# Final gain vector moved into idle FF columns, a seventh weight slot, rearranged first-tile norms and last-tile output, and DMA transposes for late attention tiles

A Trainium2 kernel in raw Bass for eight cores, reviewed for correctness before it was run.

## The reference

~~~python
import jax, jax.numpy as jnp
from jax import lax
import numpy as np
D_MODEL = 2048
BATCH = 8
SEQ = 4096
DEPTH = 1
DEC_BATCH = 16
DEC_SEQ = 64
PAST_LEN = 1024
CHUNK = 64
SGU_CHUNK = 128
SGU_WIDTH = 1024
SGU_GROUPS = 4
SGU_GDIM = SGU_WIDTH // SGU_GROUPS
POOL_WIDTH = 1024
POOL_WINDOWS = (2, 4, 8, 16)
POOL_GROUPS = len(POOL_WINDOWS)
POOL_GDIM = POOL_WIDTH // POOL_GROUPS
POOL_STATE = max(POOL_WINDOWS) - 1
N_MEM = 256
MEM_HEADS = 4
MEM_HDIM = 256
MEM_WIDTH = MEM_HEADS * MEM_HDIM
N_BRANCH = 3
D_FF = 5632
EPS = 1e-6
OFF_U = 0
OFF_V = SGU_WIDTH
OFF_B = 2 * SGU_WIDTH
OFF_Q = OFF_B + POOL_WIDTH
OFF_G = OFF_Q + MEM_WIDTH
IN_COLS = OFF_G + N_BRANCH * D_MODEL
kernel_name = 'gated_sgu_pool_memxattn_streaming_step'
def rmsnorm(x, g):
    xf = x.astype(jnp.float32)
    y = xf * lax.rsqrt(jnp.mean(xf * xf, axis=-1, keepdims=True) + EPS)
    return (y * g.astype(jnp.float32)).astype(x.dtype)
def spatial_gating(u, v, w_s, b_s, g_v, chunk_len):
    bsz, length, _ = v.shape
    n = length // chunk_len
    vn = rmsnorm(v, g_v).reshape(bsz, n, chunk_len, SGU_GROUPS, SGU_GDIM)
    idx = jnp.arange(chunk_len)
    mask = (idx[None, :] // CHUNK) <= (idx[:, None] // CHUNK)
    ws = jnp.where(mask[None], w_s[:, :chunk_len, :chunk_len], jnp.zeros((), w_s.dtype))
    mixed = jnp.einsum('gij,bnjgd->bnigd', ws, vn)
    mixed = mixed + jnp.transpose(b_s[:, :chunk_len])[None, None, :, :, None]
    return u * mixed.reshape(bsz, length, SGU_WIDTH)
def multiscale_pool(xb, prefix, pos0, w_pool, pool_scale):
    bsz, length, _ = xb.shape
    xp = jnp.concatenate([prefix.astype(xb.dtype), xb], axis=1)
    cs = jnp.cumsum(xp.astype(jnp.float32), axis=1)
    cs = jnp.concatenate([jnp.zeros((bsz, 1, POOL_WIDTH), jnp.float32), cs], axis=1)
    pos = pos0 + jnp.arange(length)
    xf = xb.astype(jnp.float32)
    outs = []
    for g, w in enumerate(POOL_WINDOWS):
        lo, hi = g * POOL_GDIM, (g + 1) * POOL_GDIM
        s = cs[:, POOL_STATE + 1:, lo:hi] - cs[:, POOL_STATE + 1 - w:POOL_STATE + 1 - w + length, lo:hi]
        cnt = jnp.minimum(pos + 1, w).astype(jnp.float32)
        pooled = s / cnt[None, :, None] - xf[..., lo:hi]
        outs.append(jnp.einsum('blc,cd->bld', pooled, w_pool[g].astype(jnp.float32)))
    out = jnp.concatenate(outs, axis=-1) * pool_scale.astype(jnp.float32)
    return out.astype(xb.dtype), xp[:, -POOL_STATE:]
def mem_kv(mem, g_mem, w_mk, w_mv):
    bsz = mem.shape[0]
    mn = rmsnorm(mem, g_mem)
    k = (mn @ w_mk).reshape(bsz, N_MEM, MEM_HEADS, MEM_HDIM)
    v = (mn @ w_mv).reshape(bsz, N_MEM, MEM_HEADS, MEM_HDIM)
    return k, v
def mem_attend(q, k, v):
    bsz, length, _ = q.shape
    qh = q.reshape(bsz, length, MEM_HEADS, MEM_HDIM)
    s = jnp.einsum('blhd,bmhd->bhlm', qh, k).astype(jnp.float32) * (MEM_HDIM ** -0.5)
    p = jax.nn.softmax(s, axis=-1).astype(v.dtype)
    o = jnp.einsum('bhlm,bmhd->blhd', p, v)
    return o.reshape(bsz, length, MEM_WIDTH)
def block(x, pool_prefix, pos0, mem_k, mem_v, chunk_len,
          g_mix, w_in, b_gate, g_sgu_v, w_sgu, b_sgu, w_pool, pool_scale,
          w_pa, w_pb, w_pc, w_o, g_ffn, w_ff_gate, w_ff_up, w_ff_down):
    bsz, length, _ = x.shape
    h = rmsnorm(x, g_mix)
    z = h @ w_in
    uv = jax.nn.gelu(z[..., OFF_U:OFF_B])
    u, v = uv[..., :SGU_WIDTH], uv[..., SGU_WIDTH:]
    xb = z[..., OFF_B:OFF_Q]
    q = z[..., OFF_Q:OFF_G]
    gates = jax.nn.sigmoid(z[..., OFF_G:] + b_gate).reshape(bsz, length, N_BRANCH, D_MODEL)
    ya = spatial_gating(u, v, w_sgu, b_sgu, g_sgu_v, chunk_len) @ w_pa
    pooled, new_pool = multiscale_pool(xb, pool_prefix, pos0, w_pool, pool_scale)
    yb = pooled @ w_pb
    yc = mem_attend(q, mem_k, mem_v) @ w_pc
    merged = gates[:, :, 0] * ya + gates[:, :, 1] * yb + gates[:, :, 2] * yc
    x = x + merged @ w_o
    hf = rmsnorm(x, g_ffn)
    x = x + (jax.nn.silu(hf @ w_ff_gate) * (hf @ w_ff_up)) @ w_ff_down
    return x, new_pool, v
def setup_inputs(seed: int = 0) -> dict:
    key = jax.random.key(seed)
    ks = jax.random.split(key, 32)
    f32 = jnp.float32
    def nrm(k, shape, scale=1.0):
        return jax.random.normal(k, shape, f32) * scale
    def gain(k, shape):
        return 1.0 + 0.05 * jax.random.normal(k, shape, f32)
    return {
        'x_prompt': nrm(ks[0], (BATCH, SEQ, D_MODEL)),
        'x_sample': nrm(ks[1], (DEC_BATCH, DEC_SEQ, D_MODEL)),
        'mem_prompt': nrm(ks[2], (BATCH, N_MEM, D_MODEL)),
        'state_pool': nrm(ks[3], (DEPTH, DEC_BATCH, POOL_STATE, POOL_WIDTH)),
        'cache_mem_k': nrm(ks[4], (DEPTH, DEC_BATCH, N_MEM, MEM_HEADS, MEM_HDIM)),
        'cache_mem_v': nrm(ks[5], (DEPTH, DEC_BATCH, N_MEM, MEM_HEADS, MEM_HDIM)),
        'g_mix': gain(ks[6], (DEPTH, D_MODEL)),
        'w_in': nrm(ks[7], (DEPTH, D_MODEL, IN_COLS), D_MODEL ** -0.5),
        'b_gate': nrm(ks[8], (DEPTH, N_BRANCH * D_MODEL), 0.02),
        'g_sgu_v': gain(ks[9], (DEPTH, SGU_WIDTH)),
        'w_sgu': nrm(ks[10], (DEPTH, SGU_GROUPS, SGU_CHUNK, SGU_CHUNK), SGU_CHUNK ** -0.5),
        'b_sgu': gain(ks[11], (DEPTH, SGU_GROUPS, SGU_CHUNK)),
        'w_pool': nrm(ks[12], (DEPTH, POOL_GROUPS, POOL_GDIM, POOL_GDIM), POOL_GDIM ** -0.5),
        'pool_scale': gain(ks[13], (DEPTH, POOL_WIDTH)),
        'g_mem': gain(ks[14], (DEPTH, D_MODEL)),
        'w_mk': nrm(ks[15], (DEPTH, D_MODEL, MEM_WIDTH), D_MODEL ** -0.5),
        'w_mv': nrm(ks[16], (DEPTH, D_MODEL, MEM_WIDTH), D_MODEL ** -0.5),
        'w_pa': nrm(ks[17], (DEPTH, SGU_WIDTH, D_MODEL), SGU_WIDTH ** -0.5),
        'w_pb': nrm(ks[18], (DEPTH, POOL_WIDTH, D_MODEL), POOL_WIDTH ** -0.5),
        'w_pc': nrm(ks[19], (DEPTH, MEM_WIDTH, D_MODEL), MEM_WIDTH ** -0.5),
        'w_o': nrm(ks[20], (DEPTH, D_MODEL, D_MODEL), D_MODEL ** -0.5),
        'g_ffn': gain(ks[21], (DEPTH, D_MODEL)),
        'w_ff_gate': nrm(ks[22], (DEPTH, D_MODEL, D_FF), D_MODEL ** -0.5),
        'w_ff_up': nrm(ks[23], (DEPTH, D_MODEL, D_FF), D_MODEL ** -0.5),
        'w_ff_down': nrm(ks[24], (DEPTH, D_FF, D_MODEL), D_FF ** -0.5),
        'g_final': gain(ks[25], (D_MODEL,)),
    }
def reference(x_prompt, x_sample, mem_prompt, state_pool, cache_mem_k, cache_mem_v,
              g_mix, w_in, b_gate, g_sgu_v, w_sgu, b_sgu, w_pool, pool_scale,
              g_mem, w_mk, w_mv, w_pa, w_pb, w_pc, w_o,
              g_ffn, w_ff_gate, w_ff_up, w_ff_down, g_final):
    xp, xs = x_prompt, x_sample
    dec_seq = x_sample.shape[1]
    pool_p, pool_s, mk_p, mv_p, v_s = [], [], [], [], []
    for l in range(DEPTH):
        lw = (g_mix[l], w_in[l], b_gate[l], g_sgu_v[l], w_sgu[l], b_sgu[l], w_pool[l], pool_scale[l],
              w_pa[l], w_pb[l], w_pc[l], w_o[l], g_ffn[l], w_ff_gate[l], w_ff_up[l], w_ff_down[l])
        mk, mv = mem_kv(mem_prompt, g_mem[l], w_mk[l], w_mv[l])
        zero_prefix = jnp.zeros((xp.shape[0], POOL_STATE, POOL_WIDTH), xp.dtype)
        xp, np_pool, _ = block(xp, zero_prefix, 0, mk, mv, SGU_CHUNK, *lw)
        pool_p.append(np_pool)
        mk_p.append(mk)
        mv_p.append(mv)
        xs, ns_pool, vrows = block(xs, state_pool[l], PAST_LEN, cache_mem_k[l], cache_mem_v[l], dec_seq, *lw)
        pool_s.append(ns_pool)
        v_s.append(vrows)
    y_prompt = rmsnorm(xp, g_final)
    y_sample = rmsnorm(xs, g_final)
    return (y_prompt, y_sample, jnp.stack(pool_p), jnp.stack(pool_s),
            jnp.stack(mk_p), jnp.stack(mv_p), jnp.stack(v_s))
~~~

## The kernel before

This version passed the check below.

Parts that the change does not touch are left out, as marked.

~~~python
import collections
import numpy as np
import concourse.bass as bass
import concourse.mybir as mybir
from concourse.bass_utils import run_bass_kernel_spmd
F32 = mybir.dt.float32
BF16 = mybir.dt.bfloat16
AF = mybir.ActivationFunctionType
ALU = mybir.AluOpType
AX = mybir.AxisListType
D = 2048
SEQ = 4096
NCORE = 8
SGUW = 1024
POOLW = 1024
MEMW = 1024
NMEM = 256
DFF = 5632
INC = 10240
OFF_U, OFF_V, OFF_B, OFF_Q, OFF_G = 0, 1024, 2048, 3072, 4096
EPS = 1e-6
WINS = (2, 4, 8, 16)
PST = 15
NFC = DFF // 128
ENGS = ("pe", "act", "dve", "pool", "sp")
# ... lines 26 to 38 left out
class Prog:
# ... lines 40 to 98 left out
    def emit(self):
        nc = self.nc
        sems = {}
        for e in ("pe", "act", "dve", "pool"):
            sems[("eng", e)] = nc.alloc_semaphore("s_" + e)
        for k in self.dma_keys:
            sems[("dma", k)] = nc.alloc_semaphore("d_" + str(k))
# ... lines 106 to 159 left out
C_GMIX, C_GFFN, C_BG, C_PSC, C_GV, C_GMEM, NCOLV = 0, 16, 32, 80, 88, 96, 112
TM = 512
# ... lines 162 to 169 left out
S_PRO, S_V, S_WO, S_RF, S_FD, S_RY, S_MX, S_SM, S_MEM, NST = 0, 16, 24, 40, 44, 60, 64, 72, 80, 96
def build_program(plan=None):
# ... lines 172 to 174 left out
    P = Prog(nc)
    ntiles = len(plan)
    def din(name, shape, dt=F32):
        return nc.dram_tensor(name, list(shape), dt, kind="ExternalInput").ap()
    def dout(name, shape):
        return nc.dram_tensor(name, list(shape), F32, kind="ExternalOutput").ap()
    def dscr(name, shape):
        return nc.dram_tensor(name, list(shape), BF16, kind="Internal").ap()
# ... lines 183 to 207 left out
    ys = dout("ys", [128, D])
    npool_p = dout("npool_p", [PST, POOLW])
    npool_s = dout("npool_s", [2 * PST, POOLW])
    mk_o = dout("mk_o", [NMEM, MEMW])
    mv_o = dout("mv_o", [NMEM, MEMW])
    sv_o = dout("sv_o", [128, SGUW])
    NBLK = 128
    WBP = dscr("wbp", [NBLK, 128, 4096])
    blk = {}
    sb = nc.alloc_sbuf_tensor
    X = sb("x32", [128, 4, D], F32)
    hT = sb("hT", [128, 16, TM], BF16)
    big = sb("big", [128, NFC * TM], BF16)
    FF = sb("FF", [128, 16 * TM], BF16)
    NSLOT = 6
    wring = [sb("wr%d" % i, [128, 4096], BF16) for i in range(NSLOT)]
    gtb = [sb("gt%d" % i, [128, TM], F32) for i in range(4)]
    t2 = sb("t2", [128, TM], F32)
    pb = sb("pb", [128, 2, 1024], BF16)
    junk = sb("junk", [128, 512], BF16)
    xbf = [sb("xbf%d" % i, [128, 512], BF16) for i in range(3)]
    Rbc = sb("rbc", [128, TM], F32)
    ones = sb("ones", [128, 128], F32)
    colv = sb("colv_s", [128, NCOLV], F32)
    ident = sb("ident", [128, 128], F32)
    identb = sb("identb", [128, 128], BF16)
    wsT32 = sb("wsT32", [128, 512], F32)
    wsT32s = sb("wsT32s", [128, 512], F32)
    bsT = sb("bsT", [128, 4, 128], F32)
    bsTs = sb("bsTs", [128, 4, 128], F32)
    wpool = sb("wpool_s", [128, 4, 2, 256], BF16)
    gfin = sb("gfin_s", [128, D], F32)
    kT0 = sb("kT", [128, 8, 256], BF16)
    Vb0 = sb("Vb", [128, 2, 1024], BF16)
    prev = sb("prev", [128, 8, 3 * PST], F32)
    invc = sb("invc", [128, 4, 16], F32)
    st = sb("stats", [128, NST], F32)
    bigf = big[:].bitcast(F32)
    FFf = FF[:].bitcast(F32)
    xn = pb[:].rearrange("p a b -> p (a b)")
    def Br(lo, hi):
        return ["B%d" % g for g in range(lo // 128, (hi + 127) // 128)]
    def Fr(lo, hi):
        return ["F%d" % g for g in range(lo // 128, (hi + 127) // 128)]
    def stc(lo, n=1):
        return ["st%d" % j for j in range(lo, lo + n)]
    NB = 8
    banks = [nc.alloc_psum_tensor("ps%d" % i, [128, 512], F32) for i in range(NB)]
# ... lines 256 to 270 left out
    WB_PASS = (2, 4, 3, 1, 4, 3, 2, 4, 0, 3, 4, 1, 3, 2, 4, 3)
    def wb_pass(n):
        return WB_PASS[n % 16]
    def wload(name, r0, nk, c0, ncol=512):
        assert nk * ncol <= 4096
        flush_wb(3)
# ... lines 277 to 302 left out
        return view, ws
    def wload2(name, c0):
        return [wload(name, 0, 8, c0), wload(name, 1024, 8, c0)]
    P.op("pool", lambda e: e.memset(ident[:], 0.0), writes=["ident"])
# ... lines 307 to 313 left out
    def xsrc_ap(sub):
        return xs if sub[0] == "s" else xp[sub[1]:sub[1] + 128, :]
    def ydst_ap(sub):
        return ys if sub[0] == "s" else yp[sub[1]:sub[1] + 128, :]
    def stage_load(t, s):
# ... lines 319 to 330 left out
    def norm_rows(*a, **k):
        norm_pre(*a, **k)
        norm_tr(*a, **k)
    def norm_pre(src, src_res, col, gcol, dstT, dst_res, s, xn=xn, xn_res=(["pb0"], ["pb1"])):
        P.op("act", lambda e: e.activation(out=xn, in_=src, func=AF.Square,
                                           accum_out=st[:, col:col + 1]),
             reads=src_res, writes=xn_res[0] + xn_res[1] + stc(col))
        r_chain(col, 1, D)
        P.op("dve", lambda e: e.tensor_scalar(out=xn, in0=src, scalar1=st[:, col:col + 1], scalar2=None,
                                              op0=ALU.mult),
             reads=src_res + stc(col), writes=xn_res[0] + xn_res[1])
    def norm_tr(src, src_res, col, gcol, dstT, dst_res, s, xn=xn, xn_res=(["pb0"], ["pb1"])):
        for half in range(2):
            tb, tbr = tbank()
            def tr(e, half=half, tb=tb):
                r = []
                for k in range(8):
# ... lines 348 to 359 left out
            free(tbr)
    def hres(half, s):
        return ["h%d_%d" % (2 * half, s), "h%d_%d" % (2 * half + 1, s)]
    def pro_sub(t, s):
# ... lines 364 to 376 left out
        norm_rows(FFf[:, j * D:(j + 1) * D], Fr(j * 4096, j * 4096 + 4096), S_PRO + s, C_GMIX, hT, hres, s)
    P.op("act", lambda e: e.dma_start(out=colv[:], in_=colv_d), writes=["colv"], dma_key="c0")
    def first_x(eng, s):
        P.op(eng, lambda e: e.dma_start(out=X[:, s, :], in_=xsrc_ap(plan[0][s])),
             writes=["x%d" % s], dma_key="xf%d" % s)
    first_x("sp", 0)
    P.op("act", lambda e: e.activation(out=junk[:, 0:128], in_=ones[:], func=AF.Square),
         reads=["ones"], writes=["junk"])
    early = {"V": [wload("w_in", 0, 8, OFF_V)]}
    first_x("pool", 1)
    early["V"].append(wload("w_in", 1024, 8, OFF_V))
    for s in range(2, len(plan[0])):
        first_x("pool", s)
    def first_norm(f, s):
        xo = 11648 + 2048 * (s % 2)
        f(X[:, s, :], ["x%d" % s], S_PRO + s, C_GMIX, hT, hres, s,
          xn=big[:, xo:xo + 2048], xn_res=(Br(xo, xo + 1024), Br(xo + 1024, xo + 2048)))
    first_norm(norm_pre, 0)
    for s in range(len(plan[0])):
        if s + 1 < len(plan[0]):
            first_norm(norm_pre, s + 1)
        first_norm(norm_tr, s)
    def sgu_consts():
        P.op("act", lambda e: e.dma_start(out=wsT32[:], in_=wsT_d.rearrange("p g i -> p (g i)")),
             writes=["wsT32"], dma_key="c1")
        P.op("act", lambda e: e.dma_start(out=bsT[:].rearrange("p g i -> p (g i)"),
                                          in_=bsgu_d.partition_broadcast(128)),
             writes=["bsT"], dma_key="c2")
    def mask_ws(e):
        v = wsT32[:].rearrange("p (g i) -> p g i", g=4)
        return e.memset(v[64:128, :, 0:64], 0.0)
# ... lines 408 to 410 left out
        b = e.dma_start(out=v[64:128, :, 64:128], in_=wsT_d[0:64, :, 0:64])
        return [a, b]
    def sample_consts():
        P.op("dve", lambda e: e.memset(wsT32s[:], 0.0), writes=["wsT32s"])
        P.op("act", lambda e: e.dma_start(out=bsTs[:].rearrange("p g i -> p (g i)"),
                                          in_=bsgus_d.partition_broadcast(128)),
             writes=["bsTs"], dma_key="c3")
    def sample_consts2():
        P.op("act", ld_wss, writes=["wsT32s"], dma_key="c5", ndma=2)
    def mem_load(s):
        P.op("act", lambda e: e.dma_start(out=gfin[:], in_=mem[s * 128:(s + 1) * 128, :]),
             writes=["gfin"], dma_key="c4")
    def gfin_load():
        P.op("act", lambda e: e.dma_start(out=gfin[:], in_=gfin_d.partition_broadcast(128)),
             writes=["gfin"], dma_key="c4")
    def load_wpool():
        P.op("pool", lambda e: e.dma_start(
            out=wpool[:].rearrange("p g k c -> p (g k) c"),
            in_=wpool_d.rearrange("g (k p) c -> p (g k) c", p=128)),
            writes=["wpool"], dma_key="c6")
    def late_consts():
        def mk_inv(e):
            r = []
            for g, w in enumerate(WINS):
                for t in range(16):
                    r.append(e.memset(invc[:, g, t:t + 1], 1.0 / min(t + 1, w)))
# ... lines 437 to 439 left out
        P.op("dve", lambda e: e.memset(prev[:], 0.0), writes=["prev"])
    out_ops = []
    def k_transposes(src, src_res, dst, dst_res):
        for mc in range(2):
            tb, tbr = tbank()
            def tr(e, mc=mc, tb=tb):
# ... lines 446 to 449 left out
                return r
            P.op("pe", tr, reads=src_res + ["identb"], writes=[tbr])
            P.op("dve", (lambda mc, tb: lambda e: e.tensor_copy(
                out=dst[:, :, mc * 128:(mc + 1) * 128],
                in_=tb[:].rearrange("p (c m) -> p c m", c=8)))(mc, tb),
                reads=[tbr], writes=dst_res)
            free(tbr)
    HM = (big[:, 20480:22528].rearrange("p (k m) -> p k m", k=8),
          pb[:].rearrange("p a b -> p (a b)").rearrange("p (k m) -> p k m", k=8))
    HMr = (Br(20480, 22528), ["pb0", "pb1"])
    def mem_norm(f, s):
        xo = 11648
        f(gfin[:], ["gfin"], S_MEM + s, C_GMEM, HM, (lambda half, s: HMr[half]), s,
          xn=big[:, xo:xo + 2048], xn_res=(Br(xo, xo + 1024), Br(xo + 1024, xo + 2048)))
    def mem_phase():
        for wi, (wname, dst) in enumerate((("w_mk", mk_o), ("w_mv", mv_o))):
            for cg in range(2):
                ws = wload2(wname, cg * 512)
                for s in range(2):
                    bk, br = bank()
                    for h2 in range(2):
                        wv, wr = ws[h2]
                        def f(e, s=s, wv=wv, bk=bk, h2=h2):
                            return [e.matmul(bk[:, :], lhsT=HM[h2][:, k, s * 128:(s + 1) * 128],
                                             rhs=wv[:, k, :], start=(h2 == 0 and k == 0),
                                             stop=(h2 == 1 and k == 7)) for k in range(8)]
                        P.op("pe", f, reads=[wr] + HMr[h2], writes=[br])
                    if wi == 1 and cg == 0 and s == 0:
                        k_transposes(Vb0, ["Vb0"], kT0[:], ["kT0"])
                    gi = cnt["x"] % 2
                    cnt["x"] += 1
                    g, gr = gtb[gi], "gt%d" % gi
                    P.op("act", (lambda g, bk: lambda e: e.activation(out=g[:], in_=bk[:, :], func=AF.Identity))(g, bk),
                         reads=[br], writes=[gr])
                    free(br)
                    out_ops.append(P.op("sp", (lambda dst, s, cg, g: lambda e: e.dma_start(
                        out=dst[s * 128:(s + 1) * 128, cg * 512:(cg + 1) * 512], in_=g[:]))(dst, s, cg, g),
                        reads=[gr], dma_key="mo%d" % gi))
                    P.op("dve", (lambda s, cg, g: lambda e: e.tensor_copy(
                        out=Vb0[:, s, cg * 512:(cg + 1) * 512], in_=g[:]))(s, cg, g),
                        reads=[gr], writes=["Vb0"])
    def final_chain(t):
        nsub = len(plan[t])
        P.op("dve", lambda e: e.tensor_reduce(
            out=st[:, S_RY:S_RY + nsub], in_=st[:, S_FD:S_FD + 4 * nsub].rearrange("p (s c) -> p s c", c=4),
            axis=AX.X, op=ALU.add), reads=stc(S_FD, 4 * nsub), writes=stc(S_RY, nsub))
        r_chain(S_RY, nsub, D)
    def last_out(s, n):
        rs = stc(S_RY + s)
        P.op("dve", lambda e: e.tensor_reduce(
            out=st[:, S_RY + s:S_RY + s + 1], in_=st[:, S_FD + 4 * s:S_FD + 4 * s + 4],
            axis=AX.X, op=ALU.add), reads=stc(S_FD + 4 * s, 4), writes=rs)
        r_chain(S_RY + s, 1, D)
        w = D // n
        for i in range(n):
            P.op("dve", (lambda i: lambda e: e.scalar_tensor_tensor(
                out=X[:, s, i * w:(i + 1) * w], in0=X[:, s, i * w:(i + 1) * w],
                scalar=st[:, S_RY + s:S_RY + s + 1], in1=gfin[:, i * w:(i + 1) * w],
                op0=ALU.mult, op1=ALU.mult))(i),
                reads=["x%d" % s, "gfin"] + rs, writes=["yl%d_%d" % (s, i)])
            out_ops.append(P.op(("sp", "act")[i % 2], (lambda i: lambda e: e.dma_start(
                out=ydst_ap(plan[-1][s])[:, i * w:(i + 1) * w], in_=X[:, s, i * w:(i + 1) * w]))(i),
                reads=["yl%d_%d" % (s, i)], dma_key="yl%d_%d" % (s, i)))
    def final_out(t, s):
        P.op("dve", lambda e: e.scalar_tensor_tensor(
            out=X[:, s, :], in0=X[:, s, :], scalar=st[:, S_RY + s:S_RY + s + 1], in1=gfin[:],
            op0=ALU.mult, op1=ALU.mult),
            reads=["x%d" % s, "gfin"] + stc(S_RY + s), writes=["x%d" % s])
        yq.append(lambda: out_ops.append(P.op(
            "act", lambda e: e.dma_start(out=ydst_ap(plan[t][s]), in_=X[:, s, :]),
            reads=["x%d" % s], dma_key="yo%d" % s)))
    yq = []
    def x_load(t):
        for s, sub in enumerate(plan[t]):
            P.op("act", (lambda s, sub: lambda e: e.dma_start(out=X[:, s, :], in_=xsrc_ap(sub)))(s, sub),
                 writes=["x%d" % s], dma_key="xr%d" % s)
    def pool_out(c0, nrows, dst, key):
        stage, sres = FFf[0:32, 3072:4096], Fr(6144, 8192)
        for half in range(2):
            bk, br = bank()
            def trp(e, half=half, bk=bk):
                r = []
                for c in range(4):
                    cc = half * 4 + c
                    r.append(e.transpose(out=bk[0:nrows, c * 128:(c + 1) * 128], in_=prev[:, cc, c0:c0 + nrows],
                                         identity=ident[:]))
# ... lines 536 to 543 left out
    def tile(t):
        subs = plan[t]
        nsub = len(subs)
        T = nsub * 128
# ... lines 548 to 554 left out
        TP = np_ * 128
# ... lines 556 to 577 left out
        L = b0
# ... lines 579 to 586 left out
        o_xb = [temp(LXe) for _ in range(3)]
        o_pt = [temp(LXe) for _ in range(4)]
        assert off[0] <= 32 * T, (off[0], T)
        wsTs = big[:, o_ws:o_ws + nsub * 512].rearrange("p (s c) -> p s c", s=nsub)
        ws_res = [Br(o_ws + s * 512, o_ws + s * 512 + 512) for s in range(nsub)]
        v32 = [(bigf[:, o // 2:o // 2 + 512], Br(o, o + 1024)) for o in o_v]
        xbc = [(bigf[:, o // 2:o // 2 + L], Br(o, o + LXe)) for o in o_xb]
        ptb = [(bigf[:, o // 2:o // 2 + L], Br(o, o + LXe)) for o in o_pt]
        kv_view = [(kT0[:], ["kT0"], Vb0[:], ["Vb0"])]
        spl, spl_res = FFf[0:32, 3072:4096], Fr(6144, 8192)
        if has_s:
            assert last and T == 384
            x3 = X[:, 3, :].bitcast(BF16)
            kTs = [x3[:, i * 2048:(i + 1) * 2048].rearrange("p (c m) -> p c m", c=8) for i in range(2)]
            vo = 44 * T
            Vbs = [big[:, vo + i * 2048:vo + (i + 1) * 2048].rearrange("p (c f) -> p c f", c=2) for i in range(2)]
            vres = [Br(vo + i * 2048, vo + (i + 1) * 2048) for i in range(2)]
            P.op("sp", lambda e: e.dma_start(out=spl[0:2 * PST, :], in_=spool), writes=spl_res, dma_key="c7")
            for i in range(2):
                P.op("pool", (lambda i: lambda e: e.dma_start(
                    out=Vbs[i], in_=cv[i].rearrange("(c p) f -> p c f", p=128)))(i),
                    writes=vres[i], dma_key="vl%d" % i)
            for i in range(2):
                kv_view.append((kTs[i], ["x3"], Vbs[i], vres[i]))
        def load_ks(i):
            P.op("pool", lambda e: e.dma_start(out=pb[:], in_=ck[i].rearrange("(c p) f -> p c f", p=128)),
                 writes=["pb0", "pb1"], dma_key="kl")
        def tr_ks(i):
            k_transposes(pb, ["pb0", "pb1"], kTs[i], ["x3"])
        def s_prev():
            for half in range(2):
                bk, br = bank()
                def trp(e, half=half, bk=bk):
                    r = []
                    for c in range(4):
                        cc = half * 4 + c
                        r.append(e.transpose(out=bk[:, c * 32:c * 32 + 2 * PST],
                                             in_=spl[0:2 * PST, cc * 128:(cc + 1) * 128],
                                             identity=ident[0:2 * PST, 0:2 * PST]))
                    return r
                P.op("pe", trp, reads=spl_res + ["ident"], writes=[br])
                P.op("dve", (lambda half, bk: lambda e: e.tensor_copy(
                    out=prev[:, half * 4:half * 4 + 4, PST:3 * PST],
                    in_=bk[:, 0:128].rearrange("p (c t) -> p c t", c=4)[:, :, 0:2 * PST]))(half, bk),
                    reads=[br], writes=["prev"])
                free(br)
        agrp = [(s * 128, 128, 0) for s in range(np_)]
        if has_s:
            agrp += [(TP, 64, 1), (TP + 64, 64, 2)]
        kvr = []
        if TP:
            kvr.append((0, TP, 0))
        if has_s:
            kvr += [(TP, 64, 1), (TP + 64, 64, 2)]
        def mm16(ws, ccol, k0=0, k1=16, bkr=None):
            bk, br = bkr if bkr is not None else bank()
            for h2 in range(2):
                a, b = max(k0, h2 * 8), min(k1, h2 * 8 + 8)
                if a >= b:
                    continue
                wv, wr = ws[h2]
                def f(e, wv=wv, a=a, b=b, h2=h2):
                    return [e.matmul(bk[:, 0:T], lhsT=wv[:, k - h2 * 8, ccol:ccol + 128], rhs=hT[:, k, 0:T],
                                     start=(k == 0), stop=(k == 15)) for k in range(a, b)]
                P.op("pe", f, reads=[wr] + hk(a, b), writes=[br])
            return bk, br
        vb = 8 * T
        def vcols(s, lo, hi):
            return vb + s * 1024 + lo, vb + s * 1024 + hi
        if not first:
            final_chain(t - 1)
        if has_s:
            load_ks(0)
        if t == 5:
            sample_consts()
        for cg in range(2):
            if has_s and cg == 1:
                tr_ks(0)
                load_ks(1)
            ws = early.pop("V") if "V" in early else wload2("w_in", OFF_V + cg * 512)
            for s in range(nsub):
                bk, br = bank()
                for h2 in range(2):
                    wv, wr = ws[h2]
                    def f(e, s=s, wv=wv, bk=bk, h2=h2):
                        return [e.matmul(bk[:, :], lhsT=hT[:, h2 * 8 + k, s * 128:(s + 1) * 128],
                                         rhs=wv[:, k, :], start=(h2 == 0 and k == 0),
                                         stop=(h2 == 1 and k == 7)) for k in range(8)]
                    P.op("pe", f, reads=[wr] + hk(h2 * 8, h2 * 8 + 8, [s]), writes=[br])
                v_, vr = v32[cnt["v"] % 2]
                cnt["v"] += 1
                P.op("act", (lambda bk, v_: lambda e: e.activation(out=v_, in_=bk[:, :], func=AF.Gelu_apprx_tanh))(bk, v_),
                     reads=[br], writes=vr)
                free(br)
                if kinds[s] == "s":
                    out_ops.append(P.op("act", (lambda cg, v_: lambda e: e.dma_start(
                        out=sv_o[:, cg * 512:(cg + 1) * 512], in_=v_))(cg, v_),
                        reads=vr, dma_key="svo"))
                c_ = S_V + cg * 4 + s
                P.op("act", (lambda v_, c_: lambda e: e.activation(
                    out=junk[:], in_=v_, func=AF.Square, accum_out=st[:, c_:c_ + 1]))(v_, c_),
                    reads=vr, writes=["junk"] + stc(c_))
                if first and (cg, s) == (0, 1):
                    sgu_consts()
                if first and (cg, s) == (1, 1):
                    mem_load(0)
                lo, hi = vcols(s, cg * 512, cg * 512 + 512)
                P.op("dve", (lambda lo, hi, v_: lambda e: e.tensor_copy(out=FF[:, lo:hi], in_=v_))(lo, hi, v_),
                     reads=vr, writes=Fr(lo, hi))
        if has_s:
            s_prev()
        if t == 5:
            sample_consts2()
        if first:
            late_consts()
        P.op("dve", lambda e: e.tensor_tensor(out=st[:, S_V:S_V + nsub], in0=st[:, S_V:S_V + nsub],
                                              in1=st[:, S_V + 4:S_V + 4 + nsub], op=ALU.add),
             reads=stc(S_V, 8), writes=stc(S_V, nsub))
        r_chain(S_V, nsub, SGUW)
        for s in range(nsub):
            wsrc = wsT32s if kinds[s] == "s" else wsT32
            P.op("dve", (lambda s, wsrc: lambda e: e.tensor_scalar(
                out=wsTs[:, s, :], in0=wsrc[:], scalar1=st[:, S_V + s:S_V + s + 1], scalar2=None,
# ... lines 710 to 712 left out
        F2r = lambda c: Bs(32 + c)
        def b_chunk(c, ws):
            g = c // 2
            w = WINS[g]
# ... lines 717 to 748 left out
            def fin(e):
                return [e.scalar_tensor_tensor(
                    out=F2(c)[:, pc0:pc0 + nt], in0=sres[:, sb0 + PST:sb0 + PST + nt],
                    scalar=1.0 / w, in1=xb[:, sb0 + PST:sb0 + PST + nt],
                    op0=ALU.mult, op1=ALU.subtract) for (sb0, nt, pc0, pv0) in segs]
            P.op("dve", fin, reads=pAr + pBr + xbr, writes=F2r(c))
            if first:
                P.op("dve", lambda e: e.tensor_tensor(
                    out=t2[:, 0:PST], in0=sres[:, PST:2 * PST], in1=invc[:, g, 0:PST], op=ALU.mult),
                    reads=pAr + pBr + ["invc"], writes=["t2"])
                P.op("dve", lambda e: e.tensor_tensor(
                    out=F2(c)[:, 0:PST], in0=t2[:, 0:PST], in1=xb[:, PST:2 * PST], op=ALU.subtract),
                    reads=["t2"] + xbr, writes=F2r(c))
        for ci, c in enumerate((4, 5, 6, 7, 0, 1, 2, 3)):
            if c % 4 == 0:
                ws = wload2("w_in", OFF_B + c * 128)
            b_chunk(c, ws)
            if yq:
                yq.pop(0)()
            if not first and ci % 4 == 3:
                final_out(t - 1, ci // 4)
            if has_s and ci == 2:
                tr_ks(1)
        def sgu(fc):
            g = fc // 2
            bk, br = bank()
            def f(e):
                return [e.matmul(bk[:, s * 128:(s + 1) * 128],
                                 lhsT=FF[:, vb + s * 1024 + fc * 128:vb + s * 1024 + (fc + 1) * 128],
                                 rhs=wsTs[:, s, g * 128:(g + 1) * 128], start=True, stop=True)
                        for s in range(nsub)]
            vr = [r for s in range(nsub) for r in Fr(vb + s * 1024 + fc * 128, vb + s * 1024 + (fc + 1) * 128)]
            P.op("pe", f, reads=vr + [r for s in range(nsub) for r in ws_res[s]], writes=[br])
            def comb(e):
                r = []
# ... lines 784 to 800 left out
        for fc in range(8):
            if fc % 4 == 0:
                ws = wload2("w_in", OFF_U + fc * 128)
            bk, br = mm16(ws, (fc % 4) * 128)
            P.op("act", (lambda fc, bk: lambda e: e.activation(out=Fv(fc), in_=bk[:, 0:T], func=AF.Gelu_apprx_tanh))(fc, bk),
                 reads=[br], writes=Fs(fc))
            free(br)
            if yq:
                yq.pop(0)()
            sgu(fc)
            if first and fc == 1:
                mem_norm(norm_pre, 0)
            if first and fc == 4:
                mem_norm(norm_tr, 0)
                mem_load(1)
            if not first and fc % 4 == 3 and 2 + fc // 4 < len(plan[t - 1]):
                final_out(t - 1, 2 + fc // 4)
        if last:
            po = pool_out(0, PST, npool_p, "npo_p")
        if first:
            load_wpool()
        for c in range(8):
            if c % 4 == 0:
                ws = wload2("w_in", OFF_Q + c * 128)
            bk, br = mm16(ws, (c % 4) * 128)
            P.op("act", (lambda c, bk: lambda e: e.activation(
                out=Fv(8 + c), in_=bk[:, 0:T], func=AF.Identity, scale=0.0625))(c, bk),
                reads=[br], writes=Fs(8 + c))
            free(br)
            if yq:
                yq.pop(0)()
            if c == 2 and last:
                po()
            if c == 2 and first:
                mem_norm(norm_pre, 1)
            if c == 5 and first:
                mem_norm(norm_tr, 1)
                gfin_load()
        if last:
            po = pool_out(PST, 2 * PST, npool_s, "npo_s")
        def Fcols(c, c0, tn):
            return Fr(c * T + c0, c * T + c0 + tn)
        def att_scores(j):
            c0, tn, kvi = agrp[j]
            kTv, kTr, _, _ = kv_view[kvi]
            pbv, pbr = pb[:, j % 2, :], "pb%d" % (j % 2)
            mxc, smc = S_MX + 4 * (j % 2), S_SM + 4 * (j % 2)
            bb = [bank(), bank()]
            def sc(e):
                r = []
                for h in range(4):
                    for dc in range(2):
                        r.append(e.matmul(bb[h // 2][0][0:tn, (h % 2) * 256:(h % 2 + 1) * 256],
                                          lhsT=FF[:, (8 + h * 2 + dc) * T + c0:(8 + h * 2 + dc) * T + c0 + tn],
                                          rhs=kTv[:, h * 2 + dc, :], start=(dc == 0), stop=(dc == 1)))
                return r
# ... lines 857 to 866 left out
            def ex(e):
                return [e.activation(out=pbv[0:tn, h * 256:(h + 1) * 256],
                                     in_=bb[h // 2][0][0:tn, (h % 2) * 256:(h % 2 + 1) * 256], func=AF.Exp,
                                     bias=st[0:tn, mxc + h:mxc + h + 1], accum_out=st[0:tn, smc + h:smc + h + 1])
                        for h in range(4)]
            P.op("act", ex, reads=[bb[0][1], bb[1][1]] + stc(mxc, 4), writes=[pbr] + stc(smc, 4))
            free(bb[0][1])
            free(bb[1][1])
            P.op("dve", lambda e: e.reciprocal(out=st[0:tn, smc:smc + 4], in_=st[0:tn, smc:smc + 4]),
                 reads=stc(smc, 4), writes=stc(smc, 4))
            def nrm(e):
                return [e.tensor_scalar(out=pbv[0:tn, h * 256:(h + 1) * 256], in0=pbv[0:tn, h * 256:(h + 1) * 256],
                                        scalar1=st[0:tn, smc + h:smc + h + 1], scalar2=None, op0=ALU.mult)
                        for h in range(4)]
            P.op("dve", nrm, reads=[pbr] + stc(smc, 4), writes=[pbr])
        def att_tr(j):
            c0, tn, kvi = agrp[j]
            pbv, pbr = pb[:, j % 2, :], "pb%d" % (j % 2)
            tb, tbr = tbank()
            def trp(e):
                return [e.transpose(out=tb[:, jj * 128:jj * 128 + tn], in_=pbv[0:tn, jj * 128:(jj + 1) * 128],
                                    identity=identb[0:tn, 0:tn]) for jj in range(8)]
            P.op("pe", trp, reads=[pbr, "identb"], writes=[tbr])
            P.op("dve", lambda e: e.tensor_copy(
                out=FF[:, 8 * T:16 * T].rearrange("p (j t) -> p j t", j=8)[:, :, c0:c0 + tn],
                in_=tb[:].rearrange("p (j t) -> p j t", j=8)[:, :, 0:tn]),
                reads=[tbr], writes=[r for k in range(8) for r in Fcols(8 + k, c0, tn)])
            free(tbr)
        def att_pv(cs):
            for c in cs:
                h, dc = c // 2, c % 2
                bk, br = bank()
                def f(e, h=h, dc=dc, bk=bk):
                    r = []
                    for (c0, ncl, kvi) in kvr:
                        Vv = kv_view[kvi][2]
                        for mc in range(2):
# ... lines 904 to 928 left out
        def proj_gate(bi, wname, src, src_res, pre=None, mid=None, post=None):
            for q in range(4):
# ... lines 931 to 933 left out
                for c4 in range(4):
                    bk, br = bank()
                    def f(e, c4=c4, bk=bk, pv=pv):
                        return [e.matmul(bk[:, 0:T], lhsT=pv[:, k, c4 * 128:(c4 + 1) * 128], rhs=src(k),
                                         start=(k == 0), stop=(k == 7)) for k in range(8)]
# ... lines 939 to 1012 left out
        for cq in range(4):
            ws = wload2("w_o", cq * 512)
            wob = {}
            def wo_half(s, h2, ws=ws, wob=wob):
                if h2 == 0:
                    wob[s] = bank()
# ... lines 1019 to 1075 left out
        for q in range(11):
# ... lines 1077 to 1079 left out
            for c4 in range(4):
                gb, gbr = g0[c4] if q == 0 else mm16(gw, c4 * 128)
                g, gr = gtb[c4], "gt%d" % c4
                P.op("dve", (lambda gb, g: lambda e: e.tensor_tensor(
                    out=g[:, 0:T], in0=Rbc[:, 0:T], in1=gb[:, 0:T], op=ALU.mult))(gb, g),
                    reads=[gbr, "Rbc"], writes=[gr])
                free(gbr)
                P.op("act", (lambda g: lambda e: e.activation(out=g[:, 0:T], in_=g[:, 0:T], func=AF.Silu))(g),
                     reads=[gr], writes=[gr])
                P.op(pl, (lambda g: lambda e: e.tensor_tensor(
                    out=g[:, 0:T], in0=g[:, 0:T], in1=Rbc[:, 0:T], op=ALU.mult))(g),
                    reads=[gr, "Rbc"], writes=[gr])
            for c4 in range(4):
                fc = q * 4 + c4
                ub, ubr = mm16(uw, c4 * 128)
                g, gr = gtb[c4], "gt%d" % c4
                P.op("dve", (lambda fc, g, ub: lambda e: e.tensor_tensor(
                    out=Bv(fc), in0=g[:, 0:T], in1=ub[:, 0:T], op=ALU.mult))(fc, g, ub),
                    reads=[gr, ubr], writes=Bs(fc))
                free(ubr)
            if not last and q in (7, 8):
                stage_load(t + 1, q - 7)
        nn = 0 if last else len(plan[t + 1])
        for cq in range(4):
            bks = [bank() for _ in range(nsub)]
            fdw = {}
            def fd_load(part, cq=cq, fdw=fdw):
                nk = 8 if part < 5 else 4
                fdw[part] = wload("w_fd", part * 1024, nk, cq * 512)
            def fd_mm(part, s, bks=bks, fdw=fdw):
                nk = 8 if part < 5 else 4
                wv, wr = fdw[part]
                bk, br = bks[s]
                def f(e):
# ... lines 1114 to 1122 left out
            def fd_out(s, cq=cq, bks=bks):
                bk, br = bks[s]
                xv = X[:, s, cq * 512:(cq + 1) * 512]
                P.op("dve", lambda e: e.tensor_tensor(out=xv, in0=xv, in1=bk[:, :], op=ALU.add),
                     reads=[br, "x%d" % s], writes=["x%d" % s])
                free(br)
                c_ = S_FD + s * 4 + cq
                P.op("act", lambda e: e.activation(
                    out=junk[:], in_=xv, func=AF.Square, accum_out=st[:, c_:c_ + 1]),
                    reads=["x%d" % s], writes=["junk"] + stc(c_))
            if last and cq == 3:
                for part in range(2):
                    fd_load(part)
                    for s in range(nsub):
                        fd_mm(part, s)
                for part in range(2, 6):
                    fd_load(part)
                for s in range(nsub):
                    for part in range(2, 6):
                        fd_mm(part, s)
                    fd_out(s)
                    last_out(s, 4 if s == nsub - 1 else 2)
                continue
            for part in range(6):
                fd_load(part)
                for s in range(nsub):
                    fd_mm(part, s)
                if part == 2 and cq < nn:
                    pro_sub(t + 1, cq)
            for s in range(nsub):
                fd_out(s)
# ... lines 1154 to 1158 left out
    flush_wb(0)
    P.finish_on("pool", out_ops)
    P.emit()
    return nc
_NC_CACHE = {}
# ... lines 1164 to 1197 left out
def kernel(**inp):
# ... lines 1199 to 1201 left out
    R = res.results
# ... lines 1203 to 1211 left out
~~~

## The change

The change frees the 8 KiB per partition held by `gfin` and spends it on a seventh weight ring slot. The gain is loaded into `FF` columns that are idle while the previous tile's output is scaled, and memory rows are staged in unused columns of `big`. First-tile norms are interleaved with the V matmuls, and the last tile's gain multiply is done ahead and its scaling split over ACT and DVE. From tile 5 on, the probability transposes of the first three attention groups move from PE and DVE to the DMA crossbar.

~~~diff
--- before.py
+++ after.py
@@ -218,9 +218,9 @@
     X = sb("x32", [128, 4, D], F32)
     hT = sb("hT", [128, 16, TM], BF16)
     big = sb("big", [128, NFC * TM], BF16)
     FF = sb("FF", [128, 16 * TM], BF16)
-    NSLOT = 6
+    NSLOT = 7
     wring = [sb("wr%d" % i, [128, 4096], BF16) for i in range(NSLOT)]
     gtb = [sb("gt%d" % i, [128, TM], F32) for i in range(4)]
     t2 = sb("t2", [128, TM], F32)
     pb = sb("pb", [128, 2, 1024], BF16)
@@ -235,9 +235,8 @@
     wsT32s = sb("wsT32s", [128, 512], F32)
     bsT = sb("bsT", [128, 4, 128], F32)
     bsTs = sb("bsTs", [128, 4, 128], F32)
     wpool = sb("wpool_s", [128, 4, 2, 256], BF16)
-    gfin = sb("gfin_s", [128, D], F32)
     kT0 = sb("kT", [128, 8, 256], BF16)
     Vb0 = sb("Vb", [128, 2, 1024], BF16)
     prev = sb("prev", [128, 8, 3 * PST], F32)
     invc = sb("invc", [128, 4, 16], F32)
@@ -391,12 +390,9 @@
         xo = 11648 + 2048 * (s % 2)
         f(X[:, s, :], ["x%d" % s], S_PRO + s, C_GMIX, hT, hres, s,
           xn=big[:, xo:xo + 2048], xn_res=(Br(xo, xo + 1024), Br(xo + 1024, xo + 2048)))
     first_norm(norm_pre, 0)
-    for s in range(len(plan[0])):
-        if s + 1 < len(plan[0]):
-            first_norm(norm_pre, s + 1)
-        first_norm(norm_tr, s)
+    first_norm(norm_pre, 1)
     def sgu_consts():
         P.op("act", lambda e: e.dma_start(out=wsT32[:], in_=wsT_d.rearrange("p g i -> p (g i)")),
              writes=["wsT32"], dma_key="c1")
         P.op("act", lambda e: e.dma_start(out=bsT[:].rearrange("p g i -> p (g i)"),
@@ -416,14 +412,21 @@
                                           in_=bsgus_d.partition_broadcast(128)),
              writes=["bsTs"], dma_key="c3")
     def sample_consts2():
         P.op("act", ld_wss, writes=["wsT32s"], dma_key="c5", ndma=2)
+    memst, memst_res = bigf[:, 6144:8192], Br(12288, 16384)
     def mem_load(s):
-        P.op("act", lambda e: e.dma_start(out=gfin[:], in_=mem[s * 128:(s + 1) * 128, :]),
-             writes=["gfin"], dma_key="c4")
-    def gfin_load():
-        P.op("act", lambda e: e.dma_start(out=gfin[:], in_=gfin_d.partition_broadcast(128)),
-             writes=["gfin"], dma_key="c4")
+        P.op("act", lambda e: e.dma_start(out=memst, in_=mem[s * 128:(s + 1) * 128, :]),
+             writes=memst_res, dma_key="c4")
+    def gain_pieces(T):
+        if T == 512:
+            return [(0, 2048, 0, Fr(0, 4096))]
+        return [(0, 1536, 0, Fr(0, 3072)), (1536, 2048, 3072, Fr(6144, 7168))]
+    def gain_load(pieces):
+        for i, (lo, hi, o, res) in enumerate(pieces):
+            P.op("act", (lambda lo, hi, o: lambda e: e.dma_start(
+                out=FFf[:, o:o + hi - lo], in_=gfin_d[lo:hi].partition_broadcast(128)))(lo, hi, o),
+                writes=res, dma_key="cg%d" % i)
     def load_wpool():
         P.op("pool", lambda e: e.dma_start(
             out=wpool[:].rearrange("p g k c -> p (g k) c"),
             in_=wpool_d.rearrange("g (k p) c -> p (g k) c", p=128)),
@@ -457,10 +460,10 @@
     HM = (big[:, 20480:22528].rearrange("p (k m) -> p k m", k=8),
           pb[:].rearrange("p a b -> p (a b)").rearrange("p (k m) -> p k m", k=8))
     HMr = (Br(20480, 22528), ["pb0", "pb1"])
     def mem_norm(f, s):
-        xo = 11648
-        f(gfin[:], ["gfin"], S_MEM + s, C_GMEM, HM, (lambda half, s: HMr[half]), s,
+        xo = 4096
+        f(memst, memst_res, S_MEM + s, C_GMEM, HM, (lambda half, s: HMr[half]), s,
           xn=big[:, xo:xo + 2048], xn_res=(Br(xo, xo + 1024), Br(xo + 1024, xo + 2048)))
     def mem_phase():
         for wi, (wname, dst) in enumerate((("w_mk", mk_o), ("w_mv", mv_o))):
             for cg in range(2):
@@ -493,29 +496,43 @@
         P.op("dve", lambda e: e.tensor_reduce(
             out=st[:, S_RY:S_RY + nsub], in_=st[:, S_FD:S_FD + 4 * nsub].rearrange("p (s c) -> p s c", c=4),
             axis=AX.X, op=ALU.add), reads=stc(S_FD, 4 * nsub), writes=stc(S_RY, nsub))
         r_chain(S_RY, nsub, D)
-    def last_out(s, n):
+    def last_out(s):
         rs = stc(S_RY + s)
         P.op("dve", lambda e: e.tensor_reduce(
             out=st[:, S_RY + s:S_RY + s + 1], in_=st[:, S_FD + 4 * s:S_FD + 4 * s + 4],
             axis=AX.X, op=ALU.add), reads=stc(S_FD + 4 * s, 4), writes=rs)
         r_chain(S_RY + s, 1, D)
-        w = D // n
-        for i in range(n):
-            P.op("dve", (lambda i: lambda e: e.scalar_tensor_tensor(
-                out=X[:, s, i * w:(i + 1) * w], in0=X[:, s, i * w:(i + 1) * w],
-                scalar=st[:, S_RY + s:S_RY + s + 1], in1=gfin[:, i * w:(i + 1) * w],
-                op0=ALU.mult, op1=ALU.mult))(i),
-                reads=["x%d" % s, "gfin"] + rs, writes=["yl%d_%d" % (s, i)])
-            out_ops.append(P.op(("sp", "act")[i % 2], (lambda i: lambda e: e.dma_start(
-                out=ydst_ap(plan[-1][s])[:, i * w:(i + 1) * w], in_=X[:, s, i * w:(i + 1) * w]))(i),
-                reads=["yl%d_%d" % (s, i)], dma_key="yl%d_%d" % (s, i)))
-    def final_out(t, s):
-        P.op("dve", lambda e: e.scalar_tensor_tensor(
-            out=X[:, s, :], in0=X[:, s, :], scalar=st[:, S_RY + s:S_RY + s + 1], in1=gfin[:],
-            op0=ALU.mult, op1=ALU.mult),
-            reads=["x%d" % s, "gfin"] + stc(S_RY + s), writes=["x%d" % s])
+        ends = (0, 768, 1536, 2048)
+        for i in range(3):
+            lo, hi = ends[i], ends[i + 1]
+            res = "yl%d_%d" % (s, i)
+            xv, gv, sc = X[:, s, lo:hi], FFf[:, lo:hi], st[:, S_RY + s:S_RY + s + 1]
+            if i == 0:
+                P.op("act", (lambda xv, sc: lambda e: e.activation(out=xv, in_=xv, func=AF.Identity, scale=sc))(xv, sc),
+                     reads=["xg%d" % s] + rs, writes=[res])
+            elif i == 1:
+                P.op("dve", (lambda xv, sc: lambda e: e.tensor_scalar(out=xv, in0=xv, scalar1=sc, scalar2=None,
+                                                                      op0=ALU.mult))(xv, sc),
+                     reads=["xg%d" % s] + rs, writes=[res])
+            else:
+                P.op("dve", (lambda xv, gv, sc: lambda e: e.scalar_tensor_tensor(
+                    out=xv, in0=xv, scalar=sc, in1=gv, op0=ALU.mult, op1=ALU.mult))(xv, gv, sc),
+                    reads=["x%d" % s] + Fr(0, 4096) + rs, writes=[res])
+            out_ops.append(P.op(("act", "sp", "sp")[i], (lambda i, lo, hi: lambda e: e.dma_start(
+                out=ydst_ap(plan[-1][s])[:, lo:hi], in_=X[:, s, lo:hi]))(i, lo, hi),
+                reads=[res], dma_key="yl%d_%d" % (s, i)))
+    def last_gain(s):
+        P.op("dve", lambda e: e.tensor_tensor(out=X[:, s, 0:1536], in0=X[:, s, 0:1536], in1=FFf[:, 0:1536],
+                                              op=ALU.mult),
+             reads=["x%d" % s] + Fr(0, 4096) + stc(S_FD + 4 * s, 3), writes=["xg%d" % s])
+    def final_out(t, s, pieces):
+        for (lo, hi, o, res) in pieces:
+            P.op("dve", (lambda lo, hi, o: lambda e: e.scalar_tensor_tensor(
+                out=X[:, s, lo:hi], in0=X[:, s, lo:hi], scalar=st[:, S_RY + s:S_RY + s + 1],
+                in1=FFf[:, o:o + hi - lo], op0=ALU.mult, op1=ALU.mult))(lo, hi, o),
+                reads=["x%d" % s] + res + stc(S_RY + s), writes=["x%d" % s])
         yq.append(lambda: out_ops.append(P.op(
             "act", lambda e: e.dma_start(out=ydst_ap(plan[t][s]), in_=X[:, s, :]),
             reads=["x%d" % s], dma_key="yo%d" % s)))
     yq = []
@@ -592,17 +609,20 @@
         v32 = [(bigf[:, o // 2:o // 2 + 512], Br(o, o + 1024)) for o in o_v]
         xbc = [(bigf[:, o // 2:o // 2 + L], Br(o, o + LXe)) for o in o_xb]
         ptb = [(bigf[:, o // 2:o // 2 + L], Br(o, o + LXe)) for o in o_pt]
         kv_view = [(kT0[:], ["kT0"], Vb0[:], ["Vb0"])]
-        spl, spl_res = FFf[0:32, 3072:4096], Fr(6144, 8192)
+        pieces = gain_pieces(T)
         if has_s:
             assert last and T == 384
             x3 = X[:, 3, :].bitcast(BF16)
             kTs = [x3[:, i * 2048:(i + 1) * 2048].rearrange("p (c m) -> p c m", c=8) for i in range(2)]
             vo = 44 * T
             Vbs = [big[:, vo + i * 2048:vo + (i + 1) * 2048].rearrange("p (c f) -> p c f", c=2) for i in range(2)]
             vres = [Br(vo + i * 2048, vo + (i + 1) * 2048) for i in range(2)]
-            P.op("sp", lambda e: e.dma_start(out=spl[0:2 * PST, :], in_=spool), writes=spl_res, dma_key="c7")
+            for i in range(2):
+                P.op("sp", (lambda i: lambda e: e.dma_start(
+                    out=gtb[i][0:2 * PST, :], in_=spool[:, i * 512:(i + 1) * 512]))(i),
+                    writes=["gt%d" % i], dma_key="c7%d" % i)
             for i in range(2):
                 P.op("pool", (lambda i: lambda e: e.dma_start(
                     out=Vbs[i], in_=cv[i].rearrange("(c p) f -> p c f", p=128)))(i),
                     writes=vres[i], dma_key="vl%d" % i)
@@ -620,12 +640,12 @@
                     r = []
                     for c in range(4):
                         cc = half * 4 + c
                         r.append(e.transpose(out=bk[:, c * 32:c * 32 + 2 * PST],
-                                             in_=spl[0:2 * PST, cc * 128:(cc + 1) * 128],
+                                             in_=gtb[half][0:2 * PST, c * 128:(c + 1) * 128],
                                              identity=ident[0:2 * PST, 0:2 * PST]))
                     return r
-                P.op("pe", trp, reads=spl_res + ["ident"], writes=[br])
+                P.op("pe", trp, reads=["gt%d" % half, "ident"], writes=[br])
                 P.op("dve", (lambda half, bk: lambda e: e.tensor_copy(
                     out=prev[:, half * 4:half * 4 + 4, PST:3 * PST],
                     in_=bk[:, 0:128].rearrange("p (c t) -> p c t", c=4)[:, :, 0:2 * PST]))(half, bk),
                     reads=[br], writes=["prev"])
@@ -663,17 +683,27 @@
             if has_s and cg == 1:
                 tr_ks(0)
                 load_ks(1)
             ws = early.pop("V") if "V" in early else wload2("w_in", OFF_V + cg * 512)
-            for s in range(nsub):
+            def v_mm(s, ws=ws):
                 bk, br = bank()
                 for h2 in range(2):
                     wv, wr = ws[h2]
-                    def f(e, s=s, wv=wv, bk=bk, h2=h2):
+                    def f(e, wv=wv, h2=h2):
                         return [e.matmul(bk[:, :], lhsT=hT[:, h2 * 8 + k, s * 128:(s + 1) * 128],
                                          rhs=wv[:, k, :], start=(h2 == 0 and k == 0),
                                          stop=(h2 == 1 and k == 7)) for k in range(8)]
                     P.op("pe", f, reads=[wr] + hk(h2 * 8, h2 * 8 + 8, [s]), writes=[br])
+                return bk, br
+            vbk = {}
+            if first and cg == 0:
+                for s in range(nsub):
+                    if s >= 2:
+                        first_norm(norm_pre, s)
+                    first_norm(norm_tr, s)
+                    vbk[s] = v_mm(s)
+            for s in range(nsub):
+                bk, br = vbk[s] if s in vbk else v_mm(s)
                 v_, vr = v32[cnt["v"] % 2]
                 cnt["v"] += 1
                 P.op("act", (lambda bk, v_: lambda e: e.activation(out=v_, in_=bk[:, :], func=AF.Gelu_apprx_tanh))(bk, v_),
                      reads=[br], writes=vr)
@@ -687,8 +717,10 @@
                     out=junk[:], in_=v_, func=AF.Square, accum_out=st[:, c_:c_ + 1]))(v_, c_),
                     reads=vr, writes=["junk"] + stc(c_))
                 if first and (cg, s) == (0, 1):
                     sgu_consts()
+                if not first and (cg, s) == (0, nsub - 1):
+                    gain_load(pieces)
                 if first and (cg, s) == (1, 1):
                     mem_load(0)
                 lo, hi = vcols(s, cg * 512, cg * 512 + 512)
                 P.op("dve", (lambda lo, hi, v_: lambda e: e.tensor_copy(out=FF[:, lo:hi], in_=v_))(lo, hi, v_),
@@ -764,10 +796,10 @@
                 ws = wload2("w_in", OFF_B + c * 128)
             b_chunk(c, ws)
             if yq:
                 yq.pop(0)()
-            if not first and ci % 4 == 3:
-                final_out(t - 1, ci // 4)
+            if not first and ci % 2 == 1 and ci // 2 < len(plan[t - 1]):
+                final_out(t - 1, ci // 2, pieces)
             if has_s and ci == 2:
                 tr_ks(1)
         def sgu(fc):
             g = fc // 2
@@ -812,10 +844,8 @@
                 mem_norm(norm_pre, 0)
             if first and fc == 4:
                 mem_norm(norm_tr, 0)
                 mem_load(1)
-            if not first and fc % 4 == 3 and 2 + fc // 4 < len(plan[t - 1]):
-                final_out(t - 1, 2 + fc // 4)
         if last:
             po = pool_out(0, PST, npool_p, "npo_p")
         if first:
             load_wpool()
@@ -834,9 +864,8 @@
             if c == 2 and first:
                 mem_norm(norm_pre, 1)
             if c == 5 and first:
                 mem_norm(norm_tr, 1)
-                gfin_load()
         if last:
             po = pool_out(PST, 2 * PST, npool_s, "npo_s")
         def Fcols(c, c0, tn):
             return Fr(c * T + c0, c * T + c0 + tn)
@@ -881,8 +910,14 @@
             P.op("dve", nrm, reads=[pbr] + stc(smc, 4), writes=[pbr])
         def att_tr(j):
             c0, tn, kvi = agrp[j]
             pbv, pbr = pb[:, j % 2, :], "pb%d" % (j % 2)
+            if t >= 5 and j < 3:
+                P.op("act", lambda e: e.dma_start_transpose(
+                    out=FF[:, 8 * T:16 * T].rearrange("p (j t) -> p j t", j=8)[:, :, c0:c0 + tn],
+                    in_=pbv[0:tn, :]),
+                    reads=[pbr], writes=[r for k in range(8) for r in Fcols(8 + k, c0, tn)], dma_key="xt")
+                return
             tb, tbr = tbank()
             def trp(e):
                 return [e.transpose(out=tb[:, jj * 128:jj * 128 + tn], in_=pbv[0:tn, jj * 128:(jj + 1) * 128],
                                     identity=identb[0:tn, 0:tn]) for jj in range(8)]
@@ -1096,8 +1131,10 @@
                 P.op("dve", (lambda fc, g, ub: lambda e: e.tensor_tensor(
                     out=Bv(fc), in0=g[:, 0:T], in1=ub[:, 0:T], op=ALU.mult))(fc, g, ub),
                     reads=[gr, ubr], writes=Bs(fc))
                 free(ubr)
+            if last and q == 2:
+                gain_load(gain_pieces(512))
             if not last and q in (7, 8):
                 stage_load(t + 1, q - 7)
         nn = 0 if last else len(plan[t + 1])
         for cq in range(4):
@@ -1137,12 +1174,14 @@
                         fd_mm(part, s)
                 for part in range(2, 6):
                     fd_load(part)
                 for s in range(nsub):
+                    last_gain(s)
+                for s in range(nsub):
                     for part in range(2, 6):
                         fd_mm(part, s)
                     fd_out(s)
-                    last_out(s, 4 if s == nsub - 1 else 2)
+                    last_out(s)
                 continue
             for part in range(6):
                 fd_load(part)
                 for s in range(nsub):
~~~

## The check

The check is the build for the chip, then a run in the instruction-level simulator with its race detector on. The run must end, and the outputs must be finite and agree with the reference within bounds. The ways it can end:

A. it passes
B. a data race: two accesses to the same memory (SBUF, PSUM or DRAM) that nothing orders, a PSUM bank conflict among them
C. a semaphore race: a wait that different increments can meet, or an increment or clear that is not ordered with a wait and can change what the wait sees
D. deadlock or hang: instructions wait on each other for ever, whether the build finds the cycle, the simulator stops, or the run times out
E. NaN or inf turns up in an output or on the way
F. wrong values: finite, but they differ from the reference by more than the check allows
G. a read of memory that was never written or still holds another tile's data, or an access out of bounds
H. the build refuses the kernel: no space, an operand or instruction that the hardware rules do not allow, or a check of the builder such as low-precision accumulation
I. the chip stops the program with an error

## The review, before the run

**DMA transpose in `att_tr` (least trusted).** This is the only transposing DMA in the code shown, and all of them are issued from ACT, so there is one transposing stream. The Trainium skill's "DMA: Bandwidth & Descriptors" asks for 2-byte data, a partition count that is a multiple of 16, an SBUF destination and 32-byte alignment.
- `pb` is BF16 and `tn` is 128 or 64. Destination offsets are multiples of 64 elements, which is 128 bytes.
- PV needs `out[p, j, t] = pbv[t, j*128+p]`. The `[128, 8, tn]` view has that shape, but the builder's handling of a 3-D destination cannot be read here.
- RAW on `nrm` goes through `pbr`. WAR on Q and RAW into PV use the same `Fcols` names as the old DVE copy.

**Semaphore `xt`.** One key serves three buffers, while most other keys belong to one buffer. The same page warns that two DMAs in flight on one semaphore can satisfy a smaller wait.
- The natural order is S0 T0 S1 T1 S2 T2 S3 T3. The exp of S2 follows T0 on ACT, and S3 does the same for T1.
- With three groups, T1 and T2 may overlap unless `Prog` serialises a key. PV then reads every column and needs the full total.
- Later writers of those `F` blocks cover whole chunks, so they also wait for the total.
- The natural order has T0 and T1 both before S2, which would be unsafe unless `Prog` serialises a key. The call order is hidden.

**Last tile.** `last_gain` rewrites `X[:, s, 0:1536]` in place under the new name `xg`.
- It reads `x%d`, so it follows the `cq` = 2 `fd_out`.
- It also reads `stc(S_FD + 4 * s, 3)`, so the three ACT Square reads of those columns are finished.
- The `cq` = 3 `fd_out` and Square touch only 1536:2048.
- The pieces 0:768, 768:1536 and 1536:2048 are disjoint, and each `yl` name orders its output DMA. The gain is applied exactly once per column.

**Gain in `FF`.**
- For T=512, the gain is at 0:4096 and V at 4096:8192.
- For T=384, the gain is at 0:3072 and 6144:7168, with V at 3072:6144.
- `final_out` runs at `ci` 1, 3, 5, 7, before the first `Fv(fc)` write. `pool_out` staging at 6144:8192 comes later and is tracked by `Fr`.
- The reload at `q == 2` of the last tile covers 0:4096. `stage_load` is skipped there, so the visible code does not overwrite it.
- Each `yq` entry pops at the next chunk, the fourth at `fc` = 0.

**Memory staging.** `memst` occupies `big` 12288:16384 and must survive the pool phase of tile 0.
- Temporaries for T=512 are 2048 for `wsTs`, 2048 for `v32`, and seven of about 1054 to 1152. They end between 11474 and 12160, below 12288.
- Pool output `Bs(32+c)` starts at 16384 and `HM` at 20480.
- The new scratch at 4096:6144 falls on pool temporaries that are finished by `fc` = 1. `wsTs` and `v32` account for the first 4096, if allocation starts at zero.

**First tile.** At most three V banks are held while `norm_tr` takes one more at a time: four of eight, with explicit `free`. In `v_mm`, `bk` and `s` belong to each call and `wv`, `h2` are bound as defaults, so late emission uses the right objects. Scratch slots alternate by `s % 2` and are tracked by `Br`.

**Sample prefix.** Each `gtb` half takes 30 rows of 512 columns, and the PE reads only those 30 partitions. The previous tile's use of `gt0` and `gt1` is ordered by name.

**Space and deadlock.** The removed `gfin` is 8192 bytes per partition and the new `wr6` is 8192 bytes, so SBUF use is unchanged. Visible dependencies point backward in program order, so no cycle appears. More weight slots only relax `flush_wb(3)`.

**Numerics.** Multiplying by gain before the reciprocal RMS only reorders fp32 products.

Chances: A 0.68, B 0.08, C 0.06, D 0.02, E 0.01, F 0.06, G 0.02, H 0.06, I 0.01.

Forecast: A

## The result

The version passed the check. It also gave the right result on a Trainium2 chip.

## Why

The run passed in the simulator with its race detector on, and the chip gave the right result. The printed lines account for most of that. The rest sits in lines left out.

**DMA transposes.** The old DVE copy and the new transfer use the same names. The transfer reads `pbr`, so it follows `nrm`. It writes `Fcols(8 + k, c0, tn)` for all eight chunks, so it takes the DVE copy's place after the score matmuls that read Q and before `att_pv`.
- The destination is `FF[:, 8 * T:16 * T]` viewed as `[128, 8, tn]`, the shape the PE path filled. The build accepted it and the values came out right, which settles the layout.
- With `tn` 128 or 64 and 2-byte data, the sizes meet the hardware limits.
- Dropping some chunks from the `writes` list could have left the PV matmuls that read those chunks unordered against the transfer, unless an earlier PE instruction had already waited for it. That variant was not run.

**One key, `xt`.** Scores of group j+2 write the `pb` slot that transpose j reads, since the slot is `j % 2`. If scores of group 2 precede transpose 1 on ACT, transpose 0 has finished before transpose 1 is issued. With three groups, transposes 1 and 2 may overlap unless `Prog` serialises a key. Whether call order or `Prog` keeps the waits exact is not shown. The pass shows that the check found no wait on `xt` that different increments can meet, but not which of the two prevents it.

**In-place gain in the last tile.** `last_gain` writes `xg%d`, a new name for bytes that earlier Squares read as `x%d`. Names alone do not order that write after those reads. The entry `stc(S_FD + 4 * s, 3)` does, because each Square writes one of those columns. Without it, DVE could have rewritten columns 1024:1536 while ACT still squared them: a race, not run. The fourth Square is closed by the `tensor_reduce` in `last_out`, which reads all four columns before any scaling. Columns 0:1536 get the gain in `last_gain`; 1536:2048 get it from `in1=gv`.

**Gain in `FF`.** For T=384, V starts at `vb = 8 * T`, which is 3072, and ends at 6144. `gain_pieces` therefore splits at 3072 and puts the remainder at 6144:7168. One block over 0:4096 would have shared 3072:4096 with the first V block. Names would have ordered the writes, but the values would have been wrong; not run. All reads by `final_out` finish being issued at `ci` 7, before the first `Fv(fc)` write and before the `pool_out` staging.

**Memory staging.** `memst` is loaded during V and read at `fc` 1, so it must survive the pool phase. By count, if allocation starts at zero, the T=512 temporaries end at or below 12160, and `memst` starts at 12288. The printed `assert off[0] <= 32 * T` allows 16384 and would not catch an overlap. A lower address could have been overwritten in order, giving wrong memory keys and values without a race; not run.

**First tile.** `v_mm` keeps `bk` and `s` per call and binds `wv` and `h2` as defaults. At most three V banks plus one transpose bank, or four V banks, make four of eight.

**Space.** `gfin` took 2048 x 4 = 8192 bytes per partition; the new slot takes 4096 x 2 = 8192.

Not settled by what is printed: how `Prog` counts DMA waits, the order of attention calls, the `reads` lists of the score and PV matmuls, where `temp` starts allocating, the bodies of `wload` and `flush_wb`, and the tile plan. The sample keys use `X[:, 3, :]`, written from the second V group on. That is safe beside `final_out(t - 1, 3, ...)` only if the tile before the last has at most three row blocks, a condition the earlier version needed too.

## On a chip

The Trainium skill's "DMA: Bandwidth & Descriptors" says two transposing streams in flight together can silently corrupt both outputs. The printed code issues them from ACT only, so there is one stream, and the reported chip run gave the right result. That run does not by itself rule out rare timings.

## The review in hindsight

The forecast was right. The deciding steps were the named dependencies of the transpose ("WAR on Q and RAW into PV use the same `Fcols` names as the old DVE copy") and the observation that `stc(S_FD + 4 * s, 3)` stands in for the ordering that the renamed resource `xg` would lose.

Three steps were thinner than they read. "More weight slots only relax `flush_wb(3)`" is a statement about a function whose body is not printed; the pass agrees with it but the text did not prove it. The last-tile paragraph closed the first three Squares and left the fourth open. The printed `tensor_reduce` in `last_out`, which reads `stc(S_FD + 4 * s, 4)`, closes it. Finally, the overlap of the sample keys with `X` slot 3, now beside a moved `final_out`, was not examined.

The doubt about `xt` was fair: printed lines do not settle it, and the review kept weight on a semaphore race.

## What to carry to other kernels

When a dependency name is changed for bytes that others still read under the old name, find the separate entry that orders the new write after those reads; here it was the statistics columns that each reader writes. When a buffer moves into idle columns of a shared one, count the neighbours' column ranges for every tile size, because name tracking orders an overlap without keeping the data alive. When several DMAs share one semaphore, check that they are serialised or that every consumer waits for the full total, as completion order across DMAs is not guaranteed.
